# A change to a kernel

A Trainium2 kernel in raw Bass. Each change is traced through the code before it is run; then its result is given, and at the end why.

## The inputs

From the reference program:

~~~python
D_MODEL = 1024
BATCH = 1
SEQ = 1024
DEPTH = 1
DEC_BATCH = 1
DEC_SEQ = 256
PAST_LEN = 128
D_MIX = D_MODEL
HY_WIDTH = D_MIX // 2
HY_STREAMS = 3
SHORT_CONV = 3
FILT_BANDS = 16
FILT_EMB = 1 + 2 * FILT_BANDS
FILT_HIDDEN = 64
DECAY_TARGET = 1e-2
FAST_DECAY_PCT = 0.3
SLOW_DECAY_PCT = 1.5
N_HEADS = 8
QK_NOPE = 64
QK_ROPE = 32
QK_DIM = QK_NOPE + QK_ROPE
V_DIM = 64
MLA_WIDTH = N_HEADS * V_DIM
Q_LORA = 256
KV_LORA = 128
ROPE_THETA = 10000.0
Q_BLOCK = 128
D_FF = 4 * D_MODEL
PLE_DIM = 256
EPS = 1e-6
IN_COLS = HY_STREAMS * HY_WIDTH + Q_LORA + KV_LORA + QK_ROPE
kernel_name = "hymba_hyena_mla_encoder"
F32 = jnp.float32
~~~

The reference program's inputs, by name, type and shape:

~~~text
x_prompt: float32 [1, 1024, 1024]
x_sample: float32 [1, 256, 1024]
p_prompt: float32 [1, 1, 1024, 256]
p_sample: float32 [1, 1, 256, 256]
attn_norm_w: float32 [1, 1024]
w_in: float32 [1, 1024, 1952]
conv_w: float32 [1, 3, 1536]
conv_b: float32 [1, 1536]
filt_w1: float32 [1, 33, 64]
filt_b1: float32 [1, 64]
filt_freq: float32 [1, 64]
filt_w2: float32 [1, 64, 64]
filt_b2: float32 [1, 64]
filt_w3: float32 [1, 64, 1024]
filt_bias: float32 [1, 512]
q_a_norm_w: float32 [1, 256]
w_q_b: float32 [1, 256, 768]
kv_a_norm_w: float32 [1, 128]
w_kv_b: float32 [1, 128, 1024]
q_norm_w: float32 [1, 96]
k_norm_w: float32 [1, 96]
hy_out_norm_w: float32 [1, 512]
mla_out_norm_w: float32 [1, 512]
w_out: float32 [1, 1024, 1024]
mlp_norm_w: float32 [1, 1024]
w_mlp1: float32 [1, 1024, 4096]
w_mlp2: float32 [1, 4096, 1024]
w_ple_gate: float32 [1, 1024, 1024]
w_ple_proj: float32 [1, 256, 1024]
ple_norm_w: float32 [1, 1024]
~~~

## The kernel

This version passes the check below. Parts that the changes do not touch are left out, as marked.

~~~python
import math
from contextlib import ExitStack
import numpy as np
import concourse.bass as bass
from concourse import mybir
F32 = mybir.dt.float32
F32R = mybir.dt.float32r
ALU = mybir.AluOpType
ACT = mybir.ActivationFunctionType
AX = mybir.AxisListType
P = 128
D = 1024
LP, LS = 1024, 256
T = LP + LS
KD = D // P
# ... lines 16 to 19 left out
BANK = 512
# ... lines 21 to 31 left out
B_IN = 0
B_ATT = B_IN + 16
# ... lines 34 to 39 stand in the diff
J_IN = 0
J_ATT = J_IN + 16
J_HY = J_ATT
J_MLA = J_HY + 8
J_MLP = J_MLA + 8
J_PLE = J_MLP + NPROD
J_GATE = J_PLE + 8
# ... lines 47 to 54 stand in the diff
          ("kr_norm", 1), ("filt_b1", 1), ("filt_freq", 1), ("filt_b2", 1), ("eps", 1)]
PCOL, _n = {}, 0
# ... lines 57 to 76 left out
        self.before, self.per = self.start + self.count, per
# ... lines 78 to 81 left out
def build(nc, A, OUT):
    with ExitStack() as ctx:
# ... lines 84 to 91 left out
        TB, GB = 4 * T, 4 * BANK
# ... lines 93 to 104 left out
        root = at("root", 20, R4 + 8 * TB)
        rinv = at("rinv", 20, R4 + 8 * TB + 96)
        gmax = at("gmax", 4, R4 + 8 * TB + 192)
        ones, ident = con[:, 0:P], con[:, P:2 * P]
# ... lines 109 to 111 left out
        def tok(t, k):
            return t[:, k * T:(k + 1) * T]
        def par(name, k=0):
            return prm[:, PCOL[name] + k:PCOL[name] + k + 1]
        SMALL = R4 + 8 * TB
# ... lines 117 to 121 left out
        kvrow = at("kvrow", P, SMALL + 832, parts=10)
# ... lines 123 to 196 left out
        dsq, dss, drc, dt = [at(n, T, R3 + k * TB) for k, n in enumerate(["dsq", "dss", "drc", "dt"])]
        X = at("X", KD * T, R4)
# ... lines 199 to 201 left out
        tiles = {}
# ... lines 203 to 206 left out
        HALF = T // 2
        def raw(name, h=None):
            t = tiles[name][0]
            return t[:, :] if h is None else t[:, h * HALF:(h + 1) * HALF]
        def hi_of(name):
            return tiles[name][1][:, 0:HALF]
        def lo_of(name):
            return tiles[name][1][:, HALF:T]
# ... lines 215 to 221 stand in the diff
        parts = [("H4", "H5"), ("H6", "H7")]
        wraw = [wst[1], wst[0], at("wraw2", 1024, R3)]
        s3_, s2_ = raw("X6")[:, 0:BANK], raw("X6")[:, BANK:2 * BANK]
        s1_, s4_ = raw("X7")[:, 0:BANK], raw("X7")[:, BANK:2 * BANK]
# ... lines 226 to 230 left out
        w2tmp = [raw("H6")[:, 0:BANK], raw("H6")[:, BANK:2 * BANK]]
        w2a = [wst[1], wraw[2], wst[0], tiles["H7"][0]]
        w2b = [at(f"w2b{p}", 1024, R3 + 4096 * (p + 1)) for p in range(4)]
        HH = [tok(XH, 4 + k) for k in range(4)]
        HL = [tok(XL, 4 + k) for k in range(4)]
# ... lines 236 to 241 stand in the diff
            return ps[:, s:s + T]
        def bank(k, n=BANK):
            return ps[:, k * BANK:k * BANK + n]
# ... lines 245 to 254 left out
        mm_done, acc_free = sem("mm_done"), sem("acc_free")
# ... lines 256 to 263 left out
        x_in = [sem(f"x_in{k}") for k in range(KD)]
# ... lines 265 to 271 left out
        kv_sq, kv_var, kvf_ready, rows_out, kvb_in = [
            sem(n) for n in ("kv_sq", "kv_var", "kvf_ready", "rows_out", "kvb_in")]
        lat_n, lat_hi, lat_lo, lat_out, latr_out, lq_out = [
            sem(n) for n in ("lat_n", "lat_hi", "lat_lo", "lat_out", "latr_out", "lq_out")]
        lq_sq, lq_ev, epsq_ready, ys_out, y_in, gated = [
            sem(n) for n in ("lq_sq", "lq_ev", "epsq_ready", "ys_out", "y_in", "gated")]
# ... lines 278 to 282 left out
        kp_mm, kp_ev, kss_mm, kss_ev, kinvt_ready, turned, rows_ready = [
            sem(n) for n in ("kp_mm", "kp_ev", "kss_mm", "kss_ev", "kinvt_ready", "turned", "rows_ready")]
# ... lines 285 to 291 left out
        diag_ready, mix_add = sem("diag_ready"), sem("mix_add")
        side_mm, side_free, res_ready = sem("side_mm"), sem("side_free"), sem("res_ready")
# ... lines 294 to 298 left out
        x_scaled = sem("x_scaled")
        n_sq, n_sum, n_rt, n_hi, n_lo = [sem(n) for n in ("n_sq", "n_sum", "n_rt", "n_hi", "n_lo")]
        h_v, h_hi, h_lo = sem("h_v"), sem("h_hi"), sem("h_lo")
        pp_sq, sig_used, y_done, y_out = sem("pp_sq"), sem("sig_used"), sem("y_done"), sem("y_out")
        p1_read, P1_READ = spec_ev, GROUPS
# ... lines 304 to 309 stand in the diff
        block = ctx.enter_context(nc.Block())
        def first_source(kk, c):
            tile, h = {B11: (T1, 0), B21: (B22, 0), T3: (T1, 1), T2: (T4, 0), T4: (T4, 1), T1: (T1, 1), B22: (B22, 1)}[c]
            return raw(combo[tile][kk], h)
# ... lines 314 to 377 left out
        def _(sp):
# ... lines 379 to 540 left out
            for k in range(3):
                sp.wait_ge(n_sq, k + 1)
                sp.wait_ge(n_lo, k + 1)
                sp.dma_start(tok(X, k), tok(A["xT"], k)).then_inc(x_in[k], 16)
            sp.wait_ge(rows_ready, 3)
            sp.dma_start(A["hyd"].rearrange("a (t p) -> (a t) p", p=P), hyf[:, :]).then_inc(rows_out, 16)
            sp.wait_ge(rows_out, 48)
            sp.wait_ge(c_f, 48)
            sp.dma_start(rhy[:, :], A["hyd"].broadcast_to([P, T])).then_inc(kscale_in[2], 16)
            sp.wait_ge(n_lo, CT)
            sp.wait_ge(n_sq, CT)
            sp.dma_start(tok(X, 3), tok(A["xT"], 3)).then_inc(x_in[3], 16)
# ... lines 553 to 555 left out
            for k in range(CT, KD):
                sp.dma_start(tok(X, k), tok(A["xT"], k)).then_inc(x_in[k], 16)
            sp.wait_ge(rows_ready, 4)
            sp.dma_start(A["kid"].rearrange("h (t p) -> (h t) p", p=P), fact[:, :]).then_inc(rows_out, 16)
            sp.wait_ge(rows_out, 64)
# ... lines 561 to 566 left out
            def store_x(j):
                sp.wait_ge(acc_free, J_MLA + j + 1)
                m = MORD[j]
                sp.dma_start(A["xd"][m], tok(X, m)).then_inc(x_in[m], 16)
            def load_w1(b):
                n = (b - 3) // 2
                if b >= 3:
                    sp.wait_ge(s_add, S_ADD + 4 * n + (3 if b % 2 == 0 else 4))
                    sp.wait_ge(w_lo, weight_lo(7 * n + (4 if b % 2 == 0 else 2)))
                sp.dma_start(wraw[b % 3][:, :], A["wm"][b]).then_inc(mw_in[b % 3], 16)
            def store_hidden(n, at_, tile, h, f):
                sp.wait_ge(h_hi, 4 * n + at_)
                sp.dma_start(A["hd"][f][:, h * HALF:(h + 1) * HALF], raw(*tile)).then_inc(h_out[n % 2], 16)
# ... lines 580 to 582 left out
            load_w1(0)
            for j in range(2, 4):
                store_x(j)
            sp.wait_ge(w_lo, B_OUT + 8)
# ... lines 587 to 594 stand in the diff
                                 A["hd"][8 * c + 2 * k + kind // 2][:, kind % 2 * HALF:(kind % 2 + 1) * HALF]
# ... lines 596 to 599 left out
            def load_sum(g):
                for p in range(4):
                    m, h = (p, g) if g < 2 else (4 + p, 3 - g)
                    sp.dma_start(tok(X, m)[:, h * HALF:(h + 1) * HALF], A["xd"][m][:, h * HALF:(h + 1) * HALF]
# ... lines 604 to 610 stand in the diff
                    sp.wait_ge(h_out[1], H_OUT + 64 * 7)
# ... lines 612 to 621 left out
                    load_hidden(0, 3)
# ... lines 623 to 629 stand in the diff
                    for p in (2, 3):
# ... lines 631 to 635 left out
            for k in range(KD):
                sp.wait_ge(x_in[k], 48)
# ... lines 638 to 655 left out
            for k in range(2):
                sp.dma_start(pst[k][:, :], tok(A["pT"], k)).then_inc(pst_in, 16)
# ... lines 658 to 661 left out
            with sp.Fori(0, 7) as m:
                sp.wait_ge(y_done, m + 1)
                sp.dma_start(OUT[:, bass.ds(m * T, T)], X[:, bass.ds(m * T, T)]).then_inc(y_out, 16)
            for c, (o, n) in enumerate(TOKENS):
                sp.wait_ge(y_done, 8 + c)
                sp.dma_start(OUT[:, 7 * T + o:7 * T + o + n], X[:, 7 * T + o:7 * T + o + n]).then_inc(y_out, 16)
            sp.wait_ge(y_out, 16 * 10)
        @block.scalar
        def _(act):
            fn = nc.scalar.activation
            def split(b, free=None):
# ... lines 673 to 675 left out
                fn(wh[b % 2][:, :], wst[b % 2][:, :], ACT.Copy).then_inc(w_hi, 1)
            def split_att(b, free=None):
# ... lines 678 to 680 left out
                fn(wh[b % 2][:, 0:BANK], wst[b % 2][:, 0:BANK], ACT.Copy).then_inc(w_hi, 1)
            def x_hi_part(k):
                act.wait_ge(x_in[k], 16)
                fn(tok(XH, k), tok(xraw, k), ACT.Identity, scale=par("attn_norm", k)).then_inc(x_hi, 1)
            def token_sums(t):
                act.wait_ge(xt_in[t % 5], 16 * (t // 5 + 1))
                fn(xt[t % 5][:, :], xt[t % 5][:, :], ACT.Square, accum_out=xsum[:, t:t + 1]).then_inc(x_sum, 1)
# ... lines 688 to 911 left out
            def output_square(k):
# ... lines 913 to 918 left out
                ins.then_inc(n_sq, 1)
# ... lines 920 to 933 left out
            for n in range(TURNS * NH):
# ... lines 935 to 958 left out
                if n == 71:
                    act.wait_ge(turned, 3)
                    fn(hyf[:, :], bank(7, P)[0:10, :], ACT.Copy).then_inc(rows_ready, 1)
# ... lines 962 to 970 left out
            def mixer_hi(k):
                act.wait_ge(om_scaled, k + 1)
                for c, o, n in SEG:
                    q = k * TZ + c
# ... lines 975 to 981 stand in the diff
            fn(fact[:, :], bank(7, P)[0:80, :], ACT.Copy).then_inc(rows_ready, 1)
# ... lines 983 to 987 left out
            def x_part(k):
                fn(xh[k], tok(X, k), ACT.Copy).then_inc(n_hi, 1)
            def scale_x(j):
                m, kk = MORD[j], j // 2
                act.wait_ge(acc_free, J_MLA + j + 1)
# ... lines 993 to 1006 stand in the diff
                    act.wait_ge(n_lo, KD + COUNT[kk, {T4: T2, T1: B11, B22: B21}[c]])
                elif kk == 3:
                    act.wait_ge(mm_done, J_MLA + KD)
                fn(hi_of(combo[c][kk]), first_source(kk, c), ACT.Copy).then_inc(n_hi, 1)
            def weight_hi(i):
                if i < 2:
                    act.wait_ge(mm_done, J_MLA + 6)
                elif i < 4:
                    act.wait_ge(mm_done, J_MLA + 8)
                else:
                    act.wait_ge(mm_done, product_done(i - 4))
                if i < 112:
                    n, q = i // 7, i % 7
                    if q in (0, 2):
                        act.wait_ge(*w1_loaded(2 * n))
                    elif q == 4:
                        act.wait_ge(*w1_loaded(2 * n + 1))
                    else:
                        act.wait_ge(s_add, S_ADD + 4 * n + {3: 1, 1: 2, 5: 3, 6: 4}[q])
                    f1, f2 = wraw[2 * n % 3], wraw[(2 * n + 1) % 3]
                    src = [f1[:, 0:BANK], s2_, f1[:, BANK:1024], s3_, f2[:, BANK:1024], s1_, s4_][q]
                else:
                    c, q, p = (i - 112) // 28, (i - 112) % 28 // 4, i % 4
                    if q < 2:
                        act.wait_ge(*w2_loaded(c, p, False))
                    elif q == 4:
                        act.wait_ge(*w2_loaded(c, p, True))
                    else:
                        act.wait_ge(s_add, second_sum(c, {2: 4 + 2 * p, 3: p, 5: 12 + p, 6: 5 + 2 * p}[q]))
                    f1, f2 = w2a[p], w2b[p]
                    src = [f1[:, 0:BANK], f1[:, BANK:1024], w2tmp[p % 2], f1[:, 0:BANK], f2[:, BANK:1024],
                           f2[:, 0:BANK], f1[:, BANK:1024]][q]
                fn(ring[i % 4][0][:, :], src, ACT.Copy).then_inc(w_hi, 1)
            def first_product_out(n):
# ... lines 1041 to 1046 stand in the diff
                fn(raw(*tile), raw(*tile), ACT.Square).then_inc(h_hi, 1)
            def second_hi(j, kk):
# ... lines 1049 to 1057 left out
                else:
                    act.wait_ge(t_add, second_added(c, {3: 0, 2: 1, 4: 2, 5: 3}[q], kk))
# ... lines 1060 to 1104 stand in the diff
                        second_hi(0, 2 * (i - 109) + kk)
            for i in range(112):
                if i == 0:
                    hidden_square(15, 4, (parts[1][0], 1))
                if i + 3 < 112:
                    weight_hi(112 + i + 3)
# ... lines 1111 to 1118 left out
                if i == 106:
# ... lines 1120 to 1122 left out
                    for k in range(2):
                        fn(xh[6 + k], pst[k][:, :], ACT.Copy).then_inc(h_hi, 1)
            split(B_PLE, (mm_done, product_done(222)))
            split(B_PLE + 1, (mm_done, product_done(223)))
            for m in range(KD):
                act.wait_ge(mm_done, J_PLE + m + 1)
# ... lines 1129 to 1136 stand in the diff
                    split(B_GATE + m // 4, (mm_done, J_PLE + m + 1))
                if m < 6:
# ... lines 1139 to 1141 left out
            for m in range(KD):
                j = J_GATE + m
                if m == 0:
                    side_root(1, D)
                act.wait_ge(mm_done, j + 1)
                act.wait_ge(acc_free, j - NPROD)
# ... lines 1148 to 1154 stand in the diff
                    for c, (o, n) in enumerate(TOKENS):
                        act.wait_ge(mm_done, j + 1 + c)
                        fn(dsq[:, o:o + n], acc(j + 1)[:, o:o + n], ACT.Sigmoid).then_inc(acc_free, 1)
# ... lines 1158 to 1160 left out
        def _(pool):
# ... lines 1162 to 1198 left out
            def first_weights(n, late):
                f1, f2 = wraw[2 * n % 3], wraw[(2 * n + 1) % 3]
                a11, a12, a21, a22 = f1[:, 0:BANK], f1[:, BANK:1024], f2[:, 0:BANK], f2[:, BANK:1024]
                if not late:
                    pool.wait_ge(*w1_loaded(2 * n))
                    pool.wait_ge(*w1_loaded(2 * n + 1))
                    if n:
                        pool.wait_ge(w_lo, weight_lo(7 * n - 7 + 3))
# ... lines 1207 to 1213 stand in the diff
                else:
                    if n:
# ... lines 1216 to 1222 stand in the diff
            first_weights(0, False)
# ... lines 1224 to 1227 left out
            def second_add(c, kind, kk):
                a, b = hid[kk]
                if kind == 0:
                    pool.wait_ge(h_in[1], H_IN + 64 * (c + 1))
                    pool.wait_ge(h_in[3], H_IN + 64 * (c + 1))
                    G.tensor_tensor(raw(a, 1), raw(b, 1), raw(a, 1), ALU.subtract).then_inc(t_add, 1)
                elif kind == 1:
                    pool.wait_ge(n_lo, operand_lo_done(28 * c + kk))
                    pool.wait_ge(t_add, second_added(c, 0, kk))
                    G.tensor_tensor(raw(a, 0), raw(a, 1), raw(a, 0), ALU.add).then_inc(t_add, 1)
                elif kind == 2:
                    pool.wait_ge(n_lo, operand_lo_done(28 * c + 4 + kk))
                    pool.wait_ge(t_add, second_added(c, 1, kk))
                    G.tensor_tensor(raw(b, 0), raw(b, 0), raw(a, 0), ALU.subtract).then_inc(t_add, 1)
                else:
                    pool.wait_ge(n_lo, operand_lo_done(28 * c + 8 + kk))
                    G.tensor_tensor(raw(a, 0), raw(b, 1), raw(a, 0), ALU.subtract).then_inc(t_add, 1)
            def second_weights(c, kind, p):
                f1, f2 = w2a[p], w2b[p]
                a11, a12, a21, a22 = f1[:, 0:BANK], f1[:, BANK:1024], f2[:, 0:BANK], f2[:, BANK:1024]
                at_ = 112 + 28 * c
                if kind == 3:
                    pool.wait_ge(*w2_loaded(c, p, True))
                    pool.wait_ge(w_lo, weight_lo(at_ + p))
                    G.tensor_tensor(a11, a11, a21, ALU.subtract).then_inc(s_add, 1)
                elif kind == 2:
                    if p >= 2:
                        pool.wait_ge(w_lo, weight_lo(at_ + 8 + p - 2))
                    elif c:
                        pool.wait_ge(w_lo, weight_lo(at_ - 28 + 8 + p + 2))
# ... lines 1258 to 1261 left out
                elif kind == 4:
                    pool.wait_ge(w_lo, weight_lo(at_ + 4 + p))
# ... lines 1264 to 1288 left out
        def _(dve):
# ... lines 1290 to 1299 left out
            def diagonal(d, col=0):
                st.settle()
                st.link(V.reciprocal(rinv[:, col:col + 10], root[:, col:col + 10]))
                for t in range(10):
                    scale(sub(d, t), ident, rinv[:, col + t:col + t + 1])
                tell(diag_ready)
# ... lines 1306 to 1312 left out
            def scale(o, a, c):
                st.did(V.tensor_scalar(o, a, c, None, ALU.mult))
            def tiles(t, k):
# ... lines 1316 to 1901 left out
            def output_scale(k):
                dve.wait_ge(hz_in[k], 48)
                for c, o, n in SEG:
                    q = slice(k * TZ + c, k * TZ + c + n)
# ... lines 1906 to 1915 stand in the diff
                j = J_HY + m
# ... lines 1917 to 1919 left out
                V.tensor_tensor(prod[m % 2][:, :], acc(j), rhy[:, :], ALU.mult).then_inc(acc_free, 1)
                dve.wait_ge(acc_free, j + 1)
                dve.wait_ge(x_in[m], 32)
                V.tensor_tensor(tok(X, m), tok(X, m), prod[m % 2][:, :], ALU.add).then_inc(res_ready, 1)
            def mla_residual(q):
# ... lines 1925 to 1927 left out
                V.tensor_tensor(tok(X, m), tok(X, m), acc(j), ALU.add).then_inc(acc_free, 1)
# ... lines 1929 to 1958 left out
            split(B_OUT + 5, (B_OUT + 1) % 2)
# ... lines 1960 to 1972 stand in the diff
                V.tensor_tensor(lo_of(name), first_source(kk, c), hi_of(name).bitcast(F32), ALU.subtract).then_inc(n_lo, 1)
            def first_add(kk, c):
                b11, b12 = raw(combo[T1][kk], 0), raw(combo[T1][kk], 1)
                b21, b22 = raw(combo[B22][kk], 0), raw(combo[B22][kk], 1)
# ... lines 1977 to 1982 stand in the diff
                    if name[0] == "X":
                        dve.wait_ge(x_in[int(name[1])], 48)
                    dve.wait_ge(t_add, added(kk, 0))
                    V.tensor_tensor(t2, b12, b11, ALU.add).then_inc(t_add, 1)
                elif c == T4:
                    dve.wait_ge(t_add, added(kk, 1))
                    V.tensor_tensor(t4, b21, t2, ALU.subtract).then_inc(t_add, 1)
                else:
                    dve.wait_ge(n_lo, KD + COUNT[kk, T3])
                    V.tensor_tensor(b12, b22, t2, ALU.subtract).then_inc(t_add, 1)
            def weight_low(i):
                if i < 112:
                    n, q = i // 7, i % 7
                    f1, f2 = wraw[2 * n % 3], wraw[(2 * n + 1) % 3]
                    src = [f1[:, 0:BANK], s2_, f1[:, BANK:1024], s3_, f2[:, BANK:1024], s1_, s4_][q]
                else:
                    q, p = (i - 112) % 28 // 4, i % 4
                    f1, f2 = w2a[p], w2b[p]
                    src = [f1[:, 0:BANK], f1[:, BANK:1024], w2tmp[p % 2], f1[:, 0:BANK], f2[:, BANK:1024],
                           f2[:, 0:BANK], f1[:, BANK:1024]][q]
                h, l = ring[i % 4]
                dve.wait_ge(w_hi, weight_lo(i))
                V.tensor_tensor(l[:, :], src, h[:, :].bitcast(F32), ALU.subtract).then_inc(w_lo, 1)
            def hidden_part(tile, h):
                V.scalar_tensor_tensor(raw(*tile), raw(*tile), 0.0, dss[:, h * HALF:(h + 1) * HALF], ALU.max, ALU.mult
                                       ).then_inc(h_v, 1)
            def product_out(i):
                n, q = i // 7, i % 7
                a, b = parts[n % 2]
                p1, u2, u3, c11 = raw(a, 0), raw(a, 1), raw(b, 0), raw(b, 1)
                done = PS_READ + 7 * n
                dve.wait_ge(mm_done, product_done(i))
                def add(to, term):
                    V.tensor_tensor(two(to), slot(i), two(term), ALU.add).then_inc(ps_read, 1)
                if q == 1:
# ... lines 2018 to 2026 stand in the diff
                    add(u3, u2)
                elif q == 4:
# ... lines 2029 to 2045 stand in the diff
                dve.wait_ge(n_hi, operand_lo_done(4 * j + kk))
                src = [raw(a, 0), raw(b, 0), raw(a, 0), raw(a, 1), raw(b, 0), raw(a, 0), raw(b, 1)][q]
                name = buf[j % 3][kk]
                V.tensor_tensor(lo_of(name), src, hi_of(name).bitcast(F32), ALU.subtract).then_inc(n_lo, 1)
            def output_sum(i):
# ... lines 2051 to 2053 left out
                x11, x12 = tok(X, p)[:, 0:HALF], tok(X, p)[:, HALF:T]
                x21, x22 = tok(X, 4 + p)[:, 0:HALF], tok(X, 4 + p)[:, HALF:T]
                s16 = raw(*first_sum[p])
                if i >= 4:
                    dve.wait_ge(ps_read, base + i - 3)
                if c == 0 and i == 0:
# ... lines 2060 to 2066 stand in the diff
                    if c:
                        add(s16)
# ... lines 2069 to 2075 left out
                elif q == 5:
# ... lines 2077 to 2080 left out
                if c == 3 and q in (2, 4, 5) or c == 0 and q == 1:
# ... lines 2082 to 2137 stand in the diff
            product_out(111)
            for i in range(112):
                if i:
                    output_sum(i - 1)
                if i + 3 < 112:
                    weight_low(112 + i + 3)
# ... lines 2144 to 2158 left out
            split(B_PLE, B_PLE % 2)
            dve.wait_ge(mm_done, product_done(223))
# ... lines 2161 to 2167 stand in the diff
                    x_part(m)
            for k in range(6, 8):
                x_part(k)
            dve.wait_ge(n_rt, 2)
            diagonal(drc)
            side_take(1, dss)
            for m in range(KD):
# ... lines 2175 to 2178 left out
                for c, (o, n) in enumerate(TOKENS if m == 7 else [(0, T)]):
                    dve.wait_ge(acc_free, J_GATE - NPROD + m + 1 + c)
                    V.tensor_tensor(dt[:, o:o + n], dt[:, o:o + n], dsq[:, o:o + n], ALU.mult).then_inc(sig_used, 1)
                    dve.wait_ge(sig_used, m + 1 + c)
                    V.tensor_tensor(tok(X, m)[:, o:o + n], tok(X, m)[:, o:o + n], dt[:, o:o + n], ALU.add).then_inc(y_done, 1)
# ... lines 2184 to 2186 left out
        def _(pe):
            mm = nc.tensor.matmul
# ... lines 2189 to 2197 left out
            def slot_ready(j):
                if j >= 2:
                    pe.wait_ge(acc_free, (j if j < J_PLE else j - NPROD) - 1)
# ... lines 2201 to 2555 left out
            def hyena_factor_turn():
                pe.wait_ge(norm_pow, 1)
                nc.tensor.transpose(bank(7, P)[0:10, :], hpow[:, :], ident).then_inc(turned, 1)
            def output_sums(k, half):
                pe.wait_ge(n_sq, CT + [1, 2, 4, 3][k])
                if k == 0 and half == 0:
                    pe.wait_ge(rows_ready, 3)
# ... lines 2563 to 2567 left out
            def output_factor_turn():
                pe.wait_ge(o_fac, 1)
                nc.tensor.transpose(bank(7, P)[0:80, :], fac[:, :], ident).then_inc(turned, 1)
            scores(0)
            scores(1)
            for n in range(TURNS * NH):
# ... lines 2574 to 2581 left out
                if n in (66, 67):
# ... lines 2583 to 2604 stand in the diff
                return {k: [f] for k, f in zip(at, steps) if k is not None}
# ... lines 2606 to 2621 left out
            def product(i, xs, waits=()):
# ... lines 2623 to 2625 left out
                for kk in range(4):
# ... lines 2627 to 2629 left out
                    for a, b in ((h, hi_of), (h, lo_of), (l, hi_of)):
                        for c in range(2):
                            ins = mm(out[:, c, :], a[:, w], two(b(xs[kk]))[:, c, :],
                                     start=kk == 0 and a is h and b is hi_of, stop=kk == 3 and a is l)
# ... lines 2634 to 2642 stand in the diff
                    pe.wait_ge(ps_read, PS_READ + u // 7 * 7 + (0, 1, 2, 3, 4, 6, 7)[u % 7])
# ... lines 2644 to 2653 stand in the diff
                    pe.wait_ge(ps_read, PS_READ + 105 + (3, 4, 6, 7)[i])
# ... lines 2655 to 2801 left out
def kernel(**inputs):
# ... lines 2803 to 2824 left out
    aps = {k: nc.dram_tensor(k, v.shape, F32, kind="ExternalInput").ap()
           for k, v in arrays.items()}
    for name in ("hz", "ys"):
        aps[name] = nc.dram_tensor(name, (CT, P, T), F32, kind="Internal").ap()
    aps["lat"] = nc.dram_tensor("lat", (3, P, T), F32, kind="Internal").ap()
    aps["lk"] = nc.dram_tensor("lk", (2, P, T), F32, kind="Internal").ap()
    aps["kvd"] = nc.dram_tensor("kvd", (1, T), F32, kind="Internal").ap()
    aps["kid"] = nc.dram_tensor("kid", (NH, T), F32, kind="Internal").ap()
    aps["xd"] = nc.dram_tensor("xd", (KD, P, T), F32, kind="Internal").ap()
    aps["hd"] = nc.dram_tensor("hd", (32, P, T), F32, kind="Internal").ap()
    aps["hyd"] = nc.dram_tensor("hyd", (1, T), F32, kind="Internal").ap()
    aps["kf"] = nc.dram_tensor("kf", (GROUPS, P, 1024), F32, kind="Internal").ap()
# ... lines 2837 to 2841 left out
~~~

## The check

Each version is built for the chip and then run in the instruction-level simulator with its race detector on. The run must end, and the outputs must be finite and agree with the reference within bounds. A version can fail by a data race, a semaphore race, a deadlock, NaN or inf, wrong values, a read of memory that it has not written, or a refusal by the build. The simulator fills memory that was never written with NaN and refuses most reads of bytes that still belong to an earlier tile.

## Change 1, to the kernel above

~~~diff
--- before.py
+++ after.py
@@ -34,6 +34,7 @@
 B_OUT = B_ATT + 7
 B_MLP = B_OUT + 8
 NPROD = 16 * 7 + 4 * 28
+THREE = 12
 B_PLE = B_MLP + NPROD
 B_GATE = B_PLE + 2
 B_END = B_GATE + 8
@@ -47,8 +48,8 @@
 MORD = [0, 4, 1, 5, 2, 6, 3, 7]
 B11, T2, B21, T3, T4, T1, B22 = range(7)
 LOWS = [(), [(0, B11), (0, B21)], [(0, T3), (0, T2)], [(1, B11), (1, B21), (0, T4)], [(1, T3), (1, T2), (0, T1)],
-        [(2, B11), (2, B21), (1, T4)], [(2, T3), (2, T2), (0, B22)],
-        [(3, B11), (3, T2), (3, B21), (2, T4), (3, T3), (1, T1), (2, T1), (3, T4), (3, T1), (1, B22), (2, B22), (3, B22)]]
+        [(2, B11), (2, B21), (1, T4)], [(2, T3), (2, T2), (3, B11)],
+        [(0, B22), (3, T2), (3, B21), (2, T4), (3, T3), (3, T4), (1, T1), (2, T1), (3, T1), (1, B22), (2, B22), (3, B22)]]
 COUNT = {kc: n + 1 for n, kc in enumerate(sum((list(t) for t in LOWS), []))}
 PARAMS = [("attn_norm", 8), ("mlp_norm", 8), ("ple_norm", 8), ("hy_norm", 4), ("mla_norm", 4),
           ("q_a", 2), ("kv_a", 1), ("conv", 48), ("filt_bias", 4), ("q_norm", 1), ("k_norm", 1),
@@ -215,7 +216,7 @@
         def two(x):
             return x.rearrange("p (b c) -> p b c", b=2)
         def slot(i):
-            n = i % 3 if i < 6 else (i - 3) % 4
+            n = i % 3 if i < THREE else (i - THREE + 3) % 4
             return ps[:, n * 1024:n * 1024 + 1024].rearrange("p (b c) -> p b c", b=2)[:, :, 0:HALF // 2]
         combo = [["U0", "U4", "V6", "H0"], ["U1", "U5", "V7", "H1"], ["U2", "U6", "W2", "H2"], ["U3", "U7", "W3", "H3"],
                  ["V2", "V5", "X1", "X3"], ["V0", "V3", "X0", "X5"], ["V1", "V4", "X4", "X2"]]
@@ -236,6 +237,8 @@
         rest = at("rest", 16 * T, R1)
         pp = [tok(rest, 4 + k) for k in range(4)] + [tok(rest, 12 + k) for k in range(4)]
         pst = [drc, dss]
+        late_x = [("H5", 5), ("H6", 6), ("H7", 7)]
+        rrow = kvrow
         ps = ctx.enter_context(nc.psum_tensor("ps", [P, 8 * BANK], F32))
         def acc(j):
             s = j % 2 * 3 * BANK
@@ -304,6 +307,7 @@
         ps_read, PS_READ = zt_ev, 10
         t_add, T_ADD = zt_mm, 10
         s_add, S_ADD = spec_mm, GROUPS
+        r_in, R_IN = y_in, 16
         h_out, H_OUT = tab_in, 80
         h_in, H_IN = hz_in, 48
         mw_in, MW_IN = xt_in + kscale_in, [32] * 5 + [16, 64, 64]
@@ -587,8 +591,21 @@
             load_w1(1)
             for j in range(4, 8):
                 store_x(j)
-            sp.wait_ge(side_mm, 3)
+            sp.wait_ge(mm_done, J_MLA + KD)
+            for name, j in late_x:
+                m = MORD[j]
+                sp.wait_ge(x_in[m], 48)
+                sp.dma_start(raw(name), A["xd"][m]).then_inc(x_in[m], 16)
+            sp.wait_ge(n_sum, 4)
             load_w1(2)
+            load_w1(3)
+            load_w1(4)
+            load_w1(5)
+            sp.wait_ge(rows_ready, 5)
+            sp.dma_start(A["kvd"].rearrange("a (t p) -> (a t) p", p=P), rrow[:, :]).then_inc(rows_out, 16)
+            sp.wait_ge(rows_out, 80)
+            sp.wait_ge(side_mm, 1)
+            sp.dma_start(dss[:, :], A["kvd"].broadcast_to([P, T])).then_inc(r_in, 16)
             def load_hidden(c, kind):
                 for k in range(4):
                     sp.dma_start(raw(hid[k][kind // 2], kind % 2),
@@ -604,7 +621,7 @@
                                  ).then_inc(x_in[g], 16)
             for n in range(16):
                 a, b = parts[n % 2]
-                if 2 * n + 3 < 32:
+                if 1 < n and 2 * n + 3 < 32:
                     load_w1(2 * n + 3)
                 if n == 15:
                     sp.wait_ge(mm_done, product_done(105))
@@ -623,7 +640,7 @@
                     sp.wait_ge(w_lo, weight_lo(7 * 15 + 4))
                     load_w2(0, 2, False)
                 store_hidden(n, 1, (b, 1), 0, 2 * n)
-                if 2 * n + 4 < 32:
+                if 0 < n and 2 * n + 4 < 32:
                     load_w1(2 * n + 4)
                 if n == 15:
                     sp.wait_ge(mm_done, product_done(105 + 3))
@@ -975,7 +992,7 @@
                     ins = fn(HH[k][:, o:o + n], om[:, q:q + n], ACT.Identity, scale=par("mla_norm", k))
                 ins.then_inc(n_hi, 1)
             def side_root(q, n):
-                act.wait_ge(side_mm, 3 * q + 1)
+                act.wait_ge(side_mm, q + 1)
                 fn(root[:, 0:10], bank(6)[:, 0:10], ACT.Sqrt, bias=par("eps"), scale=1.0 / n).then_inc(n_rt, 1)
             split(B_OUT + 2, (mm_done, J_HY + 2))
             act.wait_ge(turned, 4)
@@ -993,14 +1010,22 @@
                 name = combo[B22 if j % 2 else T1][kk]
                 if name[0] == "X":
                     act.wait_ge(x_in[int(name[1])], 48)
-                fn(raw(name), tok(X, m), ACT.Identity, scale=par("mlp_norm", m)).then_inc(x_scaled, 1)
+                for h in (1, 0) if j == 7 else ():
+                    ins = fn(raw(name, h), tok(X, m)[:, h * HALF:(h + 1) * HALF], ACT.Identity, scale=par("mlp_norm", m))
+                    ins.then_inc(x_scaled, 1)
+                if j < 7:
+                    fn(raw(name), tok(X, m), ACT.Identity, scale=par("mlp_norm", m)).then_inc(x_scaled, 1)
             def square_x(j):
-                if j:
-                    act.wait_ge(n_sum, j)
-                fn(dsq[:, :], tok(X, MORD[j]), ACT.Square).then_inc(n_sq, 1)
+                if j > 1:
+                    act.wait_ge(n_sum, j - 1)
+                fn((dsq if j else dss)[:, :], tok(X, MORD[j]), ACT.Square).then_inc(n_sq, 1)
+            def square_late(j):
+                name = late_x[j - 5][0]
+                act.wait_ge(x_in[MORD[j]], 64)
+                fn(raw(name), raw(name), ACT.Square).then_inc(n_sq, 1)
             def first_hi(kk, c):
                 if c in (B11, B21):
-                    act.wait_ge(x_scaled, 2 * kk + (1 if c == B11 else 2))
+                    act.wait_ge(x_scaled, 2 * kk + (1 if c == B11 else 3 if kk == 3 else 2))
                 else:
                     act.wait_ge(t_add, added(kk, {T3: 0, T2: 1, T4: 3, T1: 3, B22: 3}[c]))
                 if c in (T4, T1, B22):
@@ -1041,6 +1066,8 @@
                 act.wait_ge(mm_done, product_done(7 * n))
                 if n >= 2:
                     act.wait_ge(h_out[n % 2], H_OUT + 64 * (n // 2))
+                elif n:
+                    act.wait_ge(n_sum, 6)
                 fn(two(raw(parts[n % 2][0], 0)), slot(7 * n), ACT.Copy).then_inc(p1_read, 1)
             def hidden_square(n, at_, tile):
                 act.wait_ge(h_v, 4 * n + at_)
@@ -1060,45 +1087,66 @@
                 src = [raw(a, 0), raw(b, 0), raw(a, 0), raw(a, 1), raw(b, 0), raw(a, 0), raw(b, 1)][q]
                 fn(hi_of(buf[j % 3][kk]), src, ACT.Copy).then_inc(n_hi, 1)
             for j in range(KD):
+                if j == 7:
+                    weight_hi(1)
+                    weight_hi(2)
                 scale_x(j)
-                square_x(j)
+                if j == 6:
+                    weight_hi(0)
+                if j < 7:
+                    for kk, c in LOWS[j]:
+                        if kk < 3:
+                            first_hi(kk, c)
+                if j < 3:
+                    square_x(j)
+                elif 4 <= j < 6:
+                    square_x(j - 1)
                 if j in (1, 3):
                     split(B_OUT + 6 + j // 2, (mm_done, J_MLA + j + 1))
-                if j < 7:
-                    for kk, c in LOWS[j]:
-                        first_hi(kk, c)
                 if j == 6:
-                    weight_hi(0)
-                    act.wait_ge(mm_done, J_MLA + KD)
                     first_hi(3, B11)
+                    first_hi(0, B22)
+            weight_hi(3)
             first_hi(3, T2)
-            weight_hi(1)
             first_hi(3, B21)
+            first_product_out(0)
             first_hi(2, T4)
-            first_product_out(0)
-            weight_hi(2)
             first_hi(3, T3)
+            weight_hi(4)
+            square_late(5)
+            first_hi(3, T4)
             first_hi(1, T1)
             first_hi(2, T1)
-            weight_hi(3)
-            first_hi(3, T4)
-            side_root(0, D)
             first_hi(3, T1)
+            weight_hi(5)
+            square_late(6)
             for kk in range(1, 4):
                 first_hi(kk, B22)
+            weight_hi(6)
+            square_late(7)
             for i in range(1, 112):
                 n, q = i // 7, i % 7
                 a, b = parts[n % 2]
                 if q == 1 and n:
                     first_product_out(n)
-                weight_hi(i + 3)
-                if q == 3:
+                if i > 3:
+                    weight_hi(i + 3)
+                if i == 9:
+                    side_root(0, D)
+                if i == 10:
+                    act.wait_ge(turned, 5)
+                    fn(rrow[:, :], bank(6, P)[0:10, :], ACT.Copy).then_inc(rows_ready, 1)
+                if i in (13, 14):
+                    for at_, tile in enumerate(((parts[i - 13][1], 1), (parts[i - 13][0], 0), (parts[i - 13][1], 0),
+                                                (parts[i - 13][0], 1))):
+                        hidden_square(i - 13, at_ + 1, tile)
+                if n > 1 and q == 3:
                     hidden_square(n, 1, (b, 1))
-                if q == 5:
+                if n > 1 and q == 5:
                     hidden_square(n, 2, (a, 0))
-                if q == 6:
+                if n > 1 and q == 6:
                     hidden_square(n, 3, (b, 0))
-                if q == 0:
+                if n > 2 and q == 0:
                     hidden_square(n - 1, 4, (parts[(n - 1) % 2][0], 1))
                 if i in (109, 110):
                     for kk in range(2):
@@ -1129,8 +1177,9 @@
                 if m == 0:
                     act.wait_ge(w_lo, B_PLE)
                     act.wait_ge(ps_read, PS_READ + 112 + 112)
-                act.wait_ge(n_sum, KD + m)
-                fn(dsq[:, :], acc(J_PLE + m + 1), ACT.Square).then_inc(pp_sq, 1)
+                if m > 1:
+                    act.wait_ge(n_sum, KD - 1 + m - 1)
+                fn((dsq if m else dss)[:, :], acc(J_PLE + m + 1), ACT.Square).then_inc(pp_sq, 1)
                 act.wait_ge(acc_free, J_PLE - NPROD + m)
                 fn(pp[m], acc(J_PLE + m + 1), ACT.Copy).then_inc(acc_free, 1)
                 if m in (3, 7):
@@ -1148,7 +1197,7 @@
                 if m:
                     act.wait_ge(sig_used, m)
                 else:
-                    act.wait_ge(n_sum, 2 * KD)
+                    act.wait_ge(n_sum, 2 * (KD - 1))
                 if m < 7:
                     fn(dsq[:, :], acc(j + 1), ACT.Sigmoid).then_inc(acc_free, 1)
                 else:
@@ -1207,7 +1256,7 @@
                         pool.wait_ge(s_add, S_ADD + 4 * n)
                     else:
                         pool.wait_ge(x_in[6], 48)
-                        pool.wait_ge(n_sq, 8 + 6)
+                        pool.wait_ge(x_scaled, 6)
                     G.tensor_tensor(s3_, a11, a21, ALU.subtract).then_inc(s_add, 1)
                     pool.wait_ge(s_add, S_ADD + 4 * n + 1)
                     G.tensor_tensor(s2_, a22, s3_, ALU.subtract).then_inc(s_add, 1)
@@ -1216,7 +1265,7 @@
                         pool.wait_ge(w_lo, weight_lo(7 * n - 7 + 6))
                     else:
                         pool.wait_ge(x_in[7], 48)
-                        pool.wait_ge(n_sq, 8 + 8)
+                        pool.wait_ge(x_scaled, 9)
                     G.tensor_tensor(s1_, a21, a22, ALU.add).then_inc(s_add, 1)
                     pool.wait_ge(s_add, S_ADD + 4 * n + 2)
                     G.tensor_tensor(s4_, a12, s2_, ALU.subtract).then_inc(s_add, 1)
@@ -1906,10 +1955,10 @@
                     tt(om[:, q], om[:, q], fx[k][:, o:o + n], ALU.mult)
                 tell(om_scaled)
             def side_take(q, dst):
-                dve.wait_ge(side_mm, 3 * q + 2)
+                dve.wait_ge(side_mm, 3)
                 st.link(V.tensor_copy(dst[:, 0:2 * BANK], ps[:, 6 * BANK:8 * BANK]))
                 tell(side_free)
-                dve.wait_ge(side_mm, 3 * q + 3)
+                dve.wait_ge(side_mm, 4)
                 st.link(V.tensor_copy(dst[:, 2 * BANK:T], bank(6, LS)))
                 tell(side_free)
             def hyena_residual(m):
@@ -1960,13 +2009,10 @@
             def x_part(k):
                 dve.wait_ge(n_hi, KD + 28 + 112 + k + 1)
                 V.tensor_tensor(xl[k], tok(X, k), xh[k].bitcast(F32), ALU.subtract).then_inc(n_lo, 1)
-            def add_square(m, ready):
+            def add_square(m, ready, square=None):
                 dve.wait_ge(*ready)
-                if m % KD == 0:
-                    V.tensor_copy(dss[:, :], dsq[:, :]).then_inc(n_sum, 1)
-                else:
-                    dve.wait_ge(n_sum, m)
-                    V.tensor_tensor(dss[:, :], dss[:, :], dsq[:, :], ALU.add).then_inc(n_sum, 1)
+                dve.wait_ge(n_sum, m - 1)
+                V.tensor_tensor(dss[:, :], dss[:, :], dsq[:, :] if square is None else square, ALU.add).then_inc(n_sum, 1)
             def first_lo(kk, c):
                 name = combo[c][kk]
                 dve.wait_ge(n_hi, KD + COUNT[kk, c])
@@ -1977,6 +2023,8 @@
                 t2, t4 = raw(combo[T4][kk], 0), raw(combo[T4][kk], 1)
                 if c == T3:
                     dve.wait_ge(x_scaled, 2 * kk + 2)
+                    if kk >= 2:
+                        dve.wait_ge(n_sq, 8 + 5 if kk == 3 else 8 + 3)
                     V.tensor_tensor(b12, b22, b12, ALU.subtract).then_inc(t_add, 1)
                 elif c == T2:
                     name = combo[T4][kk]
@@ -2018,9 +2066,11 @@
                     dve.wait_ge(p1_read, P1_READ + n + 1)
                     add(u2, p1)
                 elif q == 2:
+                    if n < 2:
+                        dve.wait_ge(n_sum, 5 + 2 * n)
                     add(c11, p1)
                     dve.wait_ge(ps_read, done + 2)
-                    if n:
+                    if n > 1:
                         hidden_part((b, 1), 0)
                 elif q == 3:
                     dve.wait_ge(ps_read, done + 1)
@@ -2029,17 +2079,20 @@
                     dve.wait_ge(ps_read, done + 3)
                     add(p1, u3)
                     dve.wait_ge(ps_read, done + 4)
-                    hidden_part((a, 0), 0)
+                    if n > 1:
+                        hidden_part((a, 0), 0)
                 elif q == 5:
                     add(u2, u2)
                     add(u3, u3)
                     dve.wait_ge(ps_read, done + 6)
-                    hidden_part((b, 0), 1)
+                    if n > 1:
+                        hidden_part((b, 0), 1)
                 elif q == 6:
                     dve.wait_ge(ps_read, done + 5)
                     add(u2, u2)
                     dve.wait_ge(ps_read, done + 7)
-                    hidden_part((a, 1), 1)
+                    if n > 1:
+                        hidden_part((a, 1), 1)
             def second_lo(j, kk):
                 q = j % 7
                 a, b = hid[kk]
@@ -2060,7 +2113,7 @@
                     dve.wait_ge(n_lo, operand_lo_done(0))
                 if c == 0 and q in (1, 3, 5):
                     for g in {1: (0,), 3: (2, 3), 5: (1,)}[q]:
-                        dve.wait_ge(x_in[g], 48 + 64)
+                        dve.wait_ge(x_in[g], 48 + 64 + (16 if g == MORD[6] else 0))
                 def add(x):
                     return V.tensor_tensor(two(x), two(x), slot(112 + i), ALU.add)
                 if q == 0:
@@ -2082,56 +2135,76 @@
                     dve.wait_ge(ps_read, base + i + 1)
                     x = {1: x11, 2: x12, 4: x21, 5: x22}[q]
                     st.link(V.tensor_tensor(x, x, s16, ALU.add))
+            def held_hidden(n):
+                a, b = parts[n]
+                dve.wait_ge(r_in, R_IN + 16)
+                for tile, h in (((b, 1), 0), ((a, 0), 0), ((b, 0), 1), ((a, 1), 1)):
+                    hidden_part(tile, h)
+            def late_square(j):
+                add_square(j, (n_sq, 8 + j + 1), raw(late_x[j - 5][0]))
             for j in range(KD):
                 mla_residual(j)
-                if j:
-                    add_square(j - 1, (n_sq, 8 + j))
+                if j == 2:
+                    add_square(1, (n_sq, 8 + 2))
+                if j in (4, 5):
+                    add_square(j - 2, (n_sq, 8 + j - 1))
                 if j in (1, 3):
                     split(B_OUT + 6 + j // 2, (B_OUT + j // 2) % 2)
+                if j == 6:
+                    weight_low(0)
                 if j == 7:
-                    first_lo(3, B11)
+                    weight_low(1)
                 if j % 2:
                     first_add(j // 2, T3)
                     first_add(j // 2, T2)
                 if j < 7:
                     for kk, c in LOWS[j]:
-                        first_lo(kk, c)
+                        if kk < 3:
+                            first_lo(kk, c)
                 if j and j % 2 == 0:
                     first_add(j // 2 - 1, T4)
                     first_add(j // 2 - 1, T1)
                 if j == 6:
-                    weight_low(0)
+                    first_lo(3, B11)
+                    first_lo(0, B22)
             first_lo(3, T2)
-            weight_low(1)
-            add_square(7, (n_sq, 8 + 8))
             first_lo(3, B21)
+            weight_low(2)
             first_lo(2, T4)
-            weight_low(2)
             first_lo(3, T3)
+            weight_low(3)
+            product_out(1)
             first_add(3, T4)
             first_add(3, T1)
+            weight_low(4)
+            add_square(4, (n_sq, 8 + 5))
+            late_square(5)
+            first_lo(3, T4)
+            product_out(2)
+            weight_low(5)
             first_lo(1, T1)
             first_lo(2, T1)
-            weight_low(3)
-            product_out(1)
-            first_lo(3, T4)
-            product_out(2)
-            weight_low(4)
-            dve.wait_ge(n_rt, 1)
-            diagonal(dsq)
             first_lo(3, T1)
+            product_out(3)
+            weight_low(6)
             for kk in range(1, 4):
                 first_lo(kk, B22)
-            product_out(3)
-            weight_low(5)
-            side_take(0, dss)
-            hidden_part((parts[0][1], 1), 0)
             product_out(4)
-            weight_low(6)
-            for i in range(4, 112):
+            weight_low(7)
+            late_square(6)
+            for i in range(5, 112):
                 if i > 5:
                     product_out(i - 1)
                 weight_low(i + 3)
+                if i == 6:
+                    late_square(7)
+                if i == 10:
+                    dve.wait_ge(n_rt, 1)
+                    V.reciprocal(rinv[:, 0:10], root[:, 0:10]).then_inc(diag_ready, 1)
+                if i == 13:
+                    held_hidden(0)
+                if i == 14:
+                    held_hidden(1)
                 if i in (109, 110):
                     for kk in range(2):
                         second_lo(0, 2 * (i - 109) + kk)
@@ -2161,7 +2234,8 @@
             split(B_PLE + 1, (B_PLE + 1) % 2)
             dve.wait_ge(h_lo, 2)
             for m in range(KD):
-                add_square(KD + m, (pp_sq, m + 1))
+                if m:
+                    add_square(KD - 1 + m, (pp_sq, m + 1))
                 if m in (3, 7):
                     split(B_GATE + m // 4, (B_GATE + m // 4) % 2)
                 if m < 6:
@@ -2583,22 +2657,23 @@
                     hyena_sums(range(5 * (n - 66), 5 * (n - 66) + 5))
                 if n == 70:
                     hyena_factor_turn()
-            def side_sums(q):
-                if q:
-                    pe.wait_ge(side_free, 2 * q)
-                pe.wait_ge(n_sum, (q + 1) * KD)
-                for t in range(10):
+            def side_sums(q, tiles=range(10)):
+                pe.wait_ge(n_sum, (q + 1) * (KD - 1))
+                for t in tiles:
                     ins = mm(bank(6)[:, t:t + 1], sub(dss, t), ones[:, 0:1], start=True, stop=True)
-                ins.then_inc(side_mm, 1)
+                if 9 in tiles:
+                    ins.then_inc(side_mm, 1)
+            def r_turn():
+                pe.wait_ge(diag_ready, 2)
+                nc.tensor.transpose(bank(6, P)[0:10, :], rinv[:, 0:10], ident).then_inc(turned, 1)
             def side_spread(q, part):
                 pe.wait_ge(diag_ready, 2 + q)
-                d = drc if q else dsq
                 if part:
-                    pe.wait_ge(side_free, 2 * q + 1)
-                    ins = mm(bank(6, LS), ones, d[:, 2 * BANK:T], start=True, stop=True)
+                    pe.wait_ge(side_free, 1)
+                    ins = mm(bank(6, LS), ones, drc[:, 2 * BANK:T], start=True, stop=True)
                 else:
                     for n in range(2):
-                        ins = mm(bank(6 + n), ones, d[:, n * BANK:(n + 1) * BANK], start=True, stop=True)
+                        ins = mm(bank(6 + n), ones, drc[:, n * BANK:(n + 1) * BANK], start=True, stop=True)
                 ins.then_inc(side_mm, 1)
             def asides(q, *at):
                 steps = [lambda: side_sums(q), lambda: side_spread(q, 0), lambda: side_spread(q, 1)]
@@ -2634,9 +2709,9 @@
                 ins.then_inc(mm_done, 1)
             for i in range(112):
                 n, q = i // 7, i % 7
-                u = i - 3 if i < 6 else i - 4
-                if i == 6:
-                    pe.wait_ge(side_free, 2)
+                u = i - 3 if i < THREE else i - 4
+                if i == THREE:
+                    pe.wait_ge(rows_ready, 5)
                 elif u >= 0 and u % 7 == 0:
                     pe.wait_ge(p1_read, P1_READ + u // 7 + 1)
                 elif u >= 0:
@@ -2644,10 +2719,10 @@
                 product(i, combo[q], [(n_lo, KD + COUNT[kk, q]) for kk in range(4)] if n == 0 else ())
                 if i == 0:
                     pe.wait_ge(acc_free, J_MLP)
-                if i == 1:
-                    side_sums(0)
-                if i in (2, 3):
-                    side_spread(0, i - 2)
+                if i in (8, 9):
+                    side_sums(0, range(5 * (i - 8), 5 * (i - 8) + 5))
+                if i == 10:
+                    r_turn()
             for i in range(112):
                 j = i // 4
                 if i < 4:
~~~

### Trace

1. Hunks in order.
 - `THREE = 12`; `LOWS` moves (3,B11) to group 6 and (0,B22) to group 7.
 - `slot` keeps three slots until product 12.
 - New `late_x` (H5, H6, H7), `rrow = kvrow`, `r_in, R_IN = y_in, 16`.
 - SP: late loads from `xd`, earlier `load_w1(2..5)`, a row store to `kvd`, a broadcast into `dss`.
 - ACT: `side_root` count, `scale_x(7)` in halves, first square into `dss`, `square_late`, reordered issue, hidden squares of n = 0, 1 held to i = 13, 14.
 - Pool: waits on `x_scaled`.
 - DVE: `side_take`, `add_square`, `first_add` waits, `held_hidden`, the `x_in` offset, reciprocal instead of diagonal and spread.
 - PE: split `side_sums`, `r_turn`, wait `rows_ready` 5.

2. Is the order of `n_hi`/`n_lo` still that of `COUNT`? The tail counts are (2,T3)14, (2,T2)15, (3,B11)16, (0,B22)17, (3,T2)18, (3,B21)19, (2,T4)20, (3,T3)21, (3,T4)22, T1 23–25, B22 26–28. ACT issues j=6 with `kk < 3`, then (3,B11), (0,B22), then exactly that tail. DVE issues the same sequence. Products 0–6 wait for 16, 18, 19, 21, 22, 25, 28. The counts agree.

3. Sum of squares. ACT puts square 0 in `dss`, square 1 in `dsq`; `add_square(1)` waits `n_sq` 10, which covers both. Square 2 waits `n_sum` 1, square 3 waits 2, square 4 waits 3. DVE adds 1 at j=2, 2 at j=4, 3 at j=5, then 4 and the late 5, 6, 7. `n_sum` ends at 7, which is `KD - 1`. At each step the awaited add sits in a DVE iteration that needs only earlier ACT work. No cycle appears.

4. Who overwrites X tiles before their square? MORD is [0,4,1,5,2,6,3,7]. Square 2 reads X1, and `first_add(2,T2)` writes X1 behind the T3 wait `n_sq` 11. Square 3 reads X5 before `scale_x(6)` writes it: DVE's `add_square(3)` waits `n_sq` 12 ahead of `mla_residual(6)`, whose `acc_free` `scale_x(6)` waits for. Square 4 reads X2 at j=5, ahead of `scale_x(7)`. X6 goes to Pool after `x_scaled` 6, X7 after `x_scaled` 9. Scale 7 increments twice, so 9 is its second half.

5. Halves of scale 7: h=1 gives 8, h=0 gives 9. `first_add(3,T3)` reads half 1 and waits 8. `first_hi(3,B21)` reads half 0 and waits 9. `first_add(3,T4)` also reads half 0 with no direct wait; DVE has already run `first_lo(3,B21)`, whose `n_hi` follows count 9. Closed transitively.

6. Late tiles. SP waits `x_in[m]` 48, loads H5 from X6's copy, H6 from X3's, H7 from X7's, making each 64; `square_late` waits 64. The region is taken after `mm_done` J_MLA+KD. H5 is next written by `product_out(2)`, which waits `n_sum` 5. H6 is written by `first_product_out(1)`, wait `n_sum` 6. H7 by `product_out(9)`, wait `n_sum` 7. `load_sum` adds 64 to x_in[3], giving 128, and the wait is 48+64+16. The numbers meet.

7. Could ACT and DVE lock in the tail? `weight_hi(1)` precedes `scale_x(7)` and needs `s_add`+2; Pool's first pair needs only `x_scaled` 6 and weight loads 0, 1. `weight_hi(2)` needs the last MLA matmul, which needs the accumulator freed by residual 5. `weight_low(5)` precedes `first_lo(1,T1)`, while ACT's T1 highs need no low behind `weight_low(5)`. `weight_hi(5)` needs product 1 and `weight_hi(6)` product 2, both fed by then. It drains.

8. Early weights. `wraw2` spans 4096 bytes of `dsq`; `n_sum` 4 means `dsq` was read for the last time, as squares 5–7 lie in H tiles. It does not reach `dss` at 5120. Loads 3, 4, 5 wait `w_lo` for weights 2, 4, 9 and `s_add` 4, 3, 8. Weight 9 is lowered at DVE i=6, before anything needs the row store. The loop resumes with load 6 at n=1 and 7 at n=2; none is lost or doubled.

9. PSUM. Products 0–11 take banks 0–5. Product 12 takes slot 3, banks 6 and 7, after `rows_ready` 5. Product 13 takes slot 0 with u=9, also slot 0; product 16 takes slot 3 with u=12, slot 3. Product 112 is slot 3, as is 108. Bank 6 holds ten sums, read by `side_root(0)`; `r_turn` overwrites it after `diag_ready` 2, which follows `n_rt`. Different engines stay ordered, as the Trainium skill's PSUM page demands per bank.

10. The r row: `side_sums` at i=8, 9 waits `n_sum` 7, reached at DVE i=6. Root, reciprocal, transpose (turned 5), row copy, store (rows_out 80), and broadcast after `side_mm` 1, so PE has read `dss`. The skill's TensorE page gives completion in program order, so one increment on tile 9 covers both halves. ACT at i=10 needs product 10, whose u=7 needs `p1_read` from ACT i=8. Fine. The broadcast gives every partition 1/rms per token, as the diagonal product did.

11. `held_hidden` waits `R_IN + 16`. The prior total of `y_in` is on left-out lines; no printed line contradicts 16. Tile order (b,1),(a,0),(b,0),(a,1) matches ACT's `h_v` 1–4 and 5–8. `product_out` keeps the `ps_read` done+7 wait, so the DVE read-after-write is covered by a semaphore. Product 14 reaches `parts[0]` only after `h_out`.

12. PLE stage: ACT now writes `dss`, which is also `pst[1]`, after `mm_done` J_PLE+1. That matmul consumes the split of `pst`, so the split must be complete; PE's own wait is left out. `n_sum` runs 8–14, `side_sums(1)` waits 14, ACT's m=2 waits 8, the gate waits 14. `side_mm` goes 2, 3, 4, matching root and take; `diag_ready` reaches 3.

13. Nothing printed fails. The riskiest access is the DMA into `dss`, closed by `sp.wait_ge(side_mm, 1)` and by `dve.wait_ge(r_in, R_IN + 16)`. What remains is hidden aliasing of H5–H7 and the `y_in` total. The forecast is a pass.

Verdict before the run: it passes the check (chance of passing: 82 in 100).

### Result

The version passed the check. It also gave the right result on a Trainium2 chip.

## Why change 1 passed

A near version failed with a semaphore race:

~~~text
SemaphoreRace: DVE (I-7093) waits for semaphore $130 x_in3 >= 112, which can be met by SP (I-850) (incremented it to 80), SP (I-851) (incremented it to 96), SP (I-852) (incremented it to 112) and also by SP (I-851) (incremented it to 96), SP (I-852) (incremented it to 112), SP (I-853) (incremented it to 128): on hardware the wait may pass after either.
~~~

From that version to this one:

~~~diff
--- before.py
+++ after.py
@@ -2114,5 +2114,5 @@
                 if c == 0 and q in (1, 3, 5):
                     for g in {1: (0,), 3: (2, 3), 5: (1,)}[q]:
-                        dve.wait_ge(x_in[g], 48 + 64)
+                        dve.wait_ge(x_in[g], 48 + 64 + (16 if g == MORD[6] else 0))
                 def add(x):
                     return V.tensor_tensor(two(x), two(x), slot(112 + i), ALU.add)
~~~

The place most easily broken is the count on `x_in[3]`. The change adds `sp.dma_start(raw(name), A["xd"][m]).then_inc(x_in[m], 16)` for the tiles in `late_x`. Their m values are `MORD[5]` = 6, `MORD[6]` = 3 and `MORD[7]` = 7. Of these only 3 is among the groups 0 to 3 that `output_sum` waits on. `x_in[3]` therefore stands at 64, not 48, before `load_sum(3)` issues its four loads, which take it to 80, 96, 112 and 128.

The near version still waited for `48 + 64` = 112. Its message shows that value reached by I-850 to I-852, or by I-851 to I-853. Three of the four loads suffice, so one part of the sum may not have landed. The passing version's `(16 if g == MORD[6] else 0)` makes the wait 128, which needs all four. Groups 0, 1 and 2 get no late load, so 112 is still their full total.

The rule comes from the message, and the Trainium skill's DMA page agrees: DMAs do not complete in issue order, so only the full count shows that all have landed.

The passing version also gave the right result on the chip. The near version on a chip: not run.

The trace in hindsight. The forecast was right. Step 6 decided it: it found that `late_x` raises `x_in[3]` to 64, that four loads bring 128, and that the wait is 48+64+16. It did not say that a wait for 112 would be met by three of the four loads. Step 7 says that Pool's first pair needs only `x_scaled` 6 and weight loads 0 and 1. The printed code also has `pool.wait_ge(x_in[6], 48)`, which the store of X6 meets. That omission does not change its conclusion. Steps 11 and 12 rested on left-out lines: the earlier total of `y_in`, and the waits on the split of `pst`. Step 13 left open the aliasing of H5 to H7. The simulator run reported no fault on these, and the chip's output was right. Neither shows the hidden lines themselves.

To carry over. When a change adds a DMA that increments a semaphore already used later, recompute every later wait on it for each index. Each such wait must equal the full total of all the increments it relies on, and no other DMA in flight on that semaphore may be able to fill that count, so that no subset of in-flight DMAs can meet it.
